# A change to a kernel

A Trainium2 kernel in Tile. Each change is traced through the code before it is run; then its result is given, and at the end why.

## The inputs

From the reference program:

~~~python
D_MODEL = 1024
BATCH = 1
SEQ = 1024
DEPTH = 1
N_META = 16
CHUNK = 128
META_PAD = (-N_META) % CHUNK
RET_HEADS = 8
RET_DK = 64
RET_DV = 128
RET_QK_W = RET_HEADS * RET_DK
RET_V_W = RET_HEADS * RET_DV
MLA_HEADS = 8
MLA_Q_RANK = 384
MLA_KV_RANK = 256
MLA_NOPE = 64
MLA_ROPE = 32
MLA_DV = 64
MLA_QK = MLA_NOPE + MLA_ROPE
D_FF = ((-(-8 * D_MODEL // 3) + 255) // 256) * 256
ROPE_BASE = 10000.0
RMS_EPS = 1e-6
GN_EPS = 1e-5
SPLIT_SIZES = (RET_QK_W, RET_QK_W, RET_V_W, RET_V_W, MLA_Q_RANK, MLA_KV_RANK, MLA_ROPE, D_MODEL, D_MODEL)
SPLIT_IDX = tuple(int(s) for s in np.cumsum(SPLIT_SIZES)[:-1])
D_IN = int(sum(SPLIT_SIZES))
kernel_name = "hybrid_retention_mla_gated_encoder"
_drawn_inputs = setup_inputs
def setup_inputs(seed: int = 0) -> dict:
    key = jax.random.key(seed)
    ks = jax.random.split(key, 24)
    f32 = jnp.float32
    def nrm(k, shape, fan_in):
        return jax.random.normal(k, shape, f32) * (fan_in ** -0.5)
    def gain(k, shape):
        return 1.0 + 0.02 * jax.random.normal(k, shape, f32)
    h_idx = jnp.arange(RET_HEADS, dtype=f32)
    gamma = 1.0 - 2.0 ** (-5.0 - h_idx)
    decay_base = jnp.log(-jnp.log(gamma))
    return {
        'x': jax.random.normal(ks[0], (BATCH, SEQ, D_MODEL), f32),
        'meta_tokens': jax.random.normal(ks[1], (N_META, D_MODEL), f32),
        'norm_mix_w': gain(ks[2], (DEPTH, D_MODEL)),
        'w_in': nrm(ks[3], (DEPTH, D_MODEL, D_IN), D_MODEL),
        'ret_decay_fwd': decay_base[None] + 0.05 * jax.random.normal(ks[4], (DEPTH, RET_HEADS), f32),
        'ret_decay_bwd': decay_base[None] + 0.05 * jax.random.normal(ks[5], (DEPTH, RET_HEADS), f32),
        'ret_gn_w': gain(ks[6], (DEPTH, RET_V_W)),
        'w_ret_out': nrm(ks[7], (DEPTH, RET_V_W, D_MODEL), RET_V_W),
        'mla_q_norm_w': gain(ks[8], (DEPTH, MLA_Q_RANK)),
        'w_uq': nrm(ks[9], (DEPTH, MLA_Q_RANK, MLA_HEADS * MLA_QK), MLA_Q_RANK),
        'mla_kv_norm_w': gain(ks[10], (DEPTH, MLA_KV_RANK)),
        'w_uk': nrm(ks[11], (DEPTH, MLA_KV_RANK, MLA_HEADS * MLA_NOPE), MLA_KV_RANK),
        'w_uv': nrm(ks[12], (DEPTH, MLA_KV_RANK, MLA_HEADS * MLA_DV), MLA_KV_RANK),
        'w_mla_out': nrm(ks[13], (DEPTH, MLA_HEADS * MLA_DV, D_MODEL), MLA_HEADS * MLA_DV),
        'w_o': nrm(ks[14], (DEPTH, D_MODEL, D_MODEL), D_MODEL),
        'norm_ffn_w': gain(ks[15], (DEPTH, D_MODEL)),
        'w_ffn_gate': nrm(ks[16], (DEPTH, D_MODEL, D_FF), D_MODEL),
        'w_ffn_up': nrm(ks[17], (DEPTH, D_MODEL, D_FF), D_MODEL),
        'w_ffn_down': nrm(ks[18], (DEPTH, D_FF, D_MODEL), D_FF),
        'norm_final_w': gain(ks[19], (D_MODEL,)),
    }
def setup_inputs(seed=0):
    import zlib
    import numpy as np
    out = dict(_drawn_inputs(seed))
    spreads = {}
    factors = {'norm_mix_w': 3.718,
     'ret_gn_w': 7.971,
     'mla_q_norm_w': 8.0,
     'mla_kv_norm_w': 8.0,
     'norm_ffn_w': 12.805,
     'norm_final_w': 8.057}
    for name, (base, spread) in spreads.items():
        noise = np.random.default_rng([zlib.crc32(name.encode()), seed]).standard_normal(out[name].shape)
        drawn = base * np.exp(spread * noise) if base else spread * noise
        out[name] = __import__('jax').numpy.asarray(drawn.astype(out[name].dtype))
    for name, factor in factors.items():
        out[name] = (out[name] * factor).astype(out[name].dtype)
    return out
~~~

## The kernel

This version passes the check below. Parts that the changes do not touch are left out, as marked.

~~~python
from contextlib import ExitStack
import numpy as np
import concourse.bass as bass
import concourse.tile as tile
from concourse import mybir
from concourse.masks import make_identity
F32 = mybir.dt.float32
F32R = mybir.dt.float32r
AF = mybir.ActivationFunctionType
ALU = mybir.AluOpType
AX = mybir.AxisListType
PSUM = bass.MemoryType.PSUM
DRAM = bass.MemoryType.DRAM
P = 128
NS, NT, NO = 3, 3, 2
D = 1024
S = 1024
NM = 16
L = S + NM
H = 8
KT = D // P
NB = S // P
EPS = 1e-6
GN_EPS = 1e-5
RCH = ((0, 512), (512, 512))
NAMES = ("11", "t2", "t3", "n1", "21", "t4", "22")
BANK = {"11": "a", "t2": "b", "t3": "c", "n1": "d", "21": "a", "t4": "c", "22": "d"}
QCH = ((0, 384), (384, 384), (768, 256))
ACH = ((0, 384), (384, 384), (768, 272))
LINE = 16
DQ, DG, DL = 3, 3, 4
O_AT = ((6, 1), (6, 2), (6, 3), (7, 0), (7, 1), (7, 2))
C_MIX, C_FFN, C_FIN, C_GN, C_QN, C_KVN = 0, 8, 16, 24, 32, 35
NCOL = 37
def build(nc, tc, A, out):
    top = ExitStack()
    pe, act, dve, pool = nc.tensor, nc.scalar, nc.vector, nc.gpsimd
    count = [0]
    def mk(pl, shape, tag, dt=F32):
        count[0] += 1
        name = f"{tag}_{count[0]}"
        n = int(np.prod(shape[1:]))
        if n % LINE == 0:
            return pl.tile(list(shape), dt, tag=tag, name=name)
        t = pl.tile([shape[0], -(-n // LINE) * LINE], dt, tag=tag, name=name)[:, :n]
        return t if len(shape) == 2 else t.rearrange("p (a b) -> p a b", b=shape[2])
    def fill(pl, n):
        pool.memset(mk(pl, (P, n), "fill"), 0.0)
    def sb(ctx, name, bufs=1, side=None, space=None):
        kw = {"reuse_waits": "tile"}
        if side:
            kw["side"] = side
        if space is not None:
            kw["space"] = space
            if space == DRAM:
                kw = {"space": space}
        return ctx.enter_context(tc.tile_pool(name=name, bufs=bufs, **kw))
    load = nc.sync.dma_start
    store = nc.sync.dma_start
    def f(t):
        return t.bitcast(F32)
    cp = sb(top, "const")
    dram = sb(top, "scratch", space=DRAM)
    warm = mk(cp, (P, 1), "warm")
    pool.memset(warm, 0.0)
    act.activation(warm, warm, AF.Exp)
    ident = mk(cp, (P, P), "ident")
    make_identity(nc, ident)
    ones = mk(cp, (P, 1), "ones")
    pool.memset(ones, 1.0)
    eps_c = mk(cp, (P, 1), "eps")
    pool.memset(eps_c, EPS)
    gneps_c = mk(cp, (P, 1), "gneps")
    pool.memset(gneps_c, GN_EPS)
    cols = mk(cp, (P, NCOL), "cols")
    load(cols, A["cols"])
    rstd = mk(cp, (P, NB + 1), "rstd")
    rst2 = mk(cp, (P, NB + 1), "rst2")
    sq_c = mk(cp, (P, NB + 1), "sq_c")
    skv_c = mk(cp, (P, NB + 1), "skv_c")
    z_d = mk(dram, (4, 8, P, 512), "z_d")
    r_d = mk(dram, (KT, P, S), "r_d")
    s_d = mk(dram, (KT, P, S), "s_d")
    g_d = mk(dram, (KT, P, S), "g_d")
    rg_d = mk(dram, (H, P, S), "rg_d")
    v_d = mk(dram, (H, P, S), "v_d")
    vm_d = mk(dram, (H, NM, P), "vm_d")
    km_d = mk(dram, (2, NM, 256), "km_d")
    qk_d = mk(dram, (2, 4, P, S), "qk_d")
    t_d = mk(dram, (16, P, P), "t_d")
    cq_d = mk(dram, (3, 2, P, S), "cq_d")
    ckv_d = mk(dram, (2, 2, P, L), "ckv_d")
    o_d = mk(dram, (4, P, S), "o_d")
    l_d = mk(dram, (H, NB, P), "l_d")
    h_d = mk(dram, (KT, 2, P, 512), "h_d")
    f_d = mk(dram, (11, 7, P, 512), "f_d")
    def column(c):
        return cols[:, c : c + 1]
    def weights(pl, src, n, tag="w", rawpool=None):
        raw = mk(rawpool or pl, (P, n), tag + "r")
        load(raw, src)
        hi = mk(pl, (P, n), tag + "h", F32R)
        lo = mk(pl, (P, n), tag + "l", F32R)
        act.copy(hi, raw)
        dve.tensor_sub(lo, raw, f(hi))
        return hi, lo
    def mm3(ps, sh, sl, mh, ml, start, stop):
        pe.matmul(ps, sh, mh, start=start, stop=False)
        pe.matmul(ps, sh, ml, start=False, stop=False)
        pe.matmul(ps, sl, mh, start=False, stop=stop)
    def gemm(ps, w, xs, kt, lo, n):
        wh, wl = w
        for k in range(kt):
            ks = slice(k * P, (k + 1) * P)
            xh, xl = xs[k]
            mm3(ps, wh[:, ks], wl[:, ks], xh[:, lo : lo + n], xl[:, lo : lo + n], k == 0, k == kt - 1)
    def slot(pl, dt=F32):
        return mk(pl, (P, 512), "slot", dt)
    def split(t, ph, plo):
        hi, lo = slot(ph, F32R), slot(plo, F32R)
        act.copy(hi, t)
        dve.tensor_sub(lo, t, f(hi))
        return hi, lo
    def token_sums(ps, sq, lo, blocks):
        for b in blocks:
            n = P if b < NB else NM
            pe.matmul(ps[:n, b : b + 1], sq[:, b * P - lo : b * P - lo + n], ones, start=True, stop=True)
    def both(fn, blocks):
        fn(P, slice(blocks[0], min(blocks[-1] + 1, NB)))
        if blocks[-1] == NB:
            fn(NM, slice(NB, NB + 1))
    def spread(pspool, tag, dst, col, blocks, lo=0):
        for g in range(0, len(blocks), 4):
            bl = blocks[g : g + 4]
            ps = mk(pspool, (P, 512), tag)
            w = 0
            for b in bl:
                n = P if b < NB else NM
                pe.matmul(ps[:, w : w + n], col[:n, b : b + 1].broadcast_to([n, P]), ident[:n, :n], start=True, stop=True)
                w += n
            s0 = bl[0] * P - lo
            done = act.copy(dst[:, s0 : s0 + w], ps[:, :w])
        return done
    def seven(pools, srcs, blocks, meta=None):
        wr, ws, wh_, wl_, pm_ = pools
        nq = len(blocks)
        n = nq * P
        a11, a21, a22, a12 = [slot(wr)[:, :n] for _ in range(4)]
        for i, t in enumerate((a11, a21, a22, a12)):
            load(t, srcs[i])
        s1, s2 = [slot(ws)[:, :n] for _ in range(2)]
        pool.tensor_add(s1, a21, a22)
        pool.tensor_sub(s2, s1, a11)
        pool.tensor_sub(a21, a21, a11)
        side = {"11": a11, "t2": s2, "t3": a21, "n1": s1, "21": a12, "t4": a22, "22": s2}
        banks, w, begun = {}, {}, []
        def prod(b, qs=range(nq)):
            k = BANK[b]
            begins = k not in banks
            if begins:
                banks[k] = mk(pm_, (P, 512), "mm")
            ps = banks[k]
            if not len(qs):
                return ps
            if b not in w:
                if b == "22":
                    pool.tensor_sub(s2, s2, a12)
                hi, low = slot(wh_, F32R)[:, :n], slot(wl_, F32R)[:, :n]
                act.copy(hi, side[b])
                dve.tensor_sub(low, side[b], f(hi))
                w[b] = hi, low
            wh, wl = w[b]
            for q in qs:
                ks = slice(q * P, q * P + P)
                xh, xl = blocks[q][b]
                for i, (sw, sx) in enumerate(((wh, xh), (wh, xl), (wl, xh))):
                    pe.matmul(ps, sw[:, ks], sx, start=begins and q == qs[0] and i == 0,
                              stop=q == nq - 1 and i == 2, skip_group_check=True)
                if meta and b in meta[1]:
                    c, stat = meta[1][b]
                    for sw in (wh, wl):
                        pe.matmul(meta[0][:48, c : c + P], stat[q], sw[:, ks], start=not begun,
                                  stop=False, skip_group_check=True)
                        begun.append(1)
            return ps
        return prod
    def seven_out(prod, pl, post, rest=None):
        rest = rest or {}
        r = [rest.get(b, range(4)) for b in NAMES]
        e, v = slot(pl), slot(pl)
        act.copy(e, prod("11", r[0]))
        dve.tensor_add(e, prod("t2", r[1]), e)
        dve.tensor_add(v, prod("t3", r[2]), e)
        dve.tensor_sub(v, v, prod("n1", r[3]))
        post("22", v)
        post("11", prod("21"))
        t = slot(pl)
        dve.tensor_add(t, prod("t4"), e)
        post("21", t)
        dve.tensor_sub(e, e, prod("22"))
        post("12", e)
    def half(name):
        return slice(0, 512) if name[1] == "1" else slice(512, 1024)
    right, right2 = ExitStack(), ExitStack()
    edge = sb(top, "edge", side="right").tile([P, 8], F32, tag="edge", name="edge")
    pool.memset(edge, 0.0)
    with ExitStack() as c1:
        rfill = sb(right, "rfill", 1, side="right")
        fill(rfill, 32)
        mid = ExitStack()
        bta = sb(mid, "tokens_a", 4, side="right")
        mp = sb(mid, "misc", 1, side="right")
        btb = sb(c1, "tokens_b", 4)
        wr1, ws1 = sb(c1, "w1r", 5), sb(c1, "w1s", 2)
        wh1, wl1 = sb(c1, "w1h", 3), sb(c1, "w1l", 3)
        cr = sb(c1, "c1", 6)
        pm = sb(c1, "ps_mm", 4, space=PSUM)
        pc = sb(c1, "ps_core", 4, space=PSUM)
        w7 = (wr1, ws1, wh1, wl1, pm)
        rstd_b = mk(mp, (P, L), "rstd_b")
        um = mk(mp, (P, KT, 48), "um", F32R)
        umd = mk(mp, (P, 4, 48), "umd", F32R)
        places = [bta]
        def block(nm):
            pl = places[0] if nm in ("11", "t2") else btb
            return [mk(pl, (P, 512), t + nm, F32R) for t in "hl"]
        def bsplit(nm, t):
            hi, lo = block(nm)
            act.copy(hi, t)
            dve.tensor_sub(lo, t, f(hi))
            return hi, lo
        def bscale(nm, t, col):
            hi, lo = block(nm)
            act.mul(hi, t, col)
            dve.scalar_tensor_tensor(lo, t, col, f(hi), ALU.mult, ALU.subtract)
            return hi, lo
        def win(i):
            return [A["w_in"][i, b] for b in range(4)]
        def side_copy(name, t):
            if name != "11":
                return t
            g = slot(cr)
            act.copy(g, t)
            return g
        def rg_post(j):
            def post(name, t):
                store(rg_d[2 * j + int(name[0]) - 1, :, half(name)], side_copy(name, t))
            return post
        def rest_out(group, pl):
            for prod, e, post in group:
                dve.tensor_add(e, prod("t2"), e)
            vs = [slot(pl) for _ in group]
            for (prod, e, post), v in zip(group, vs):
                dve.tensor_sub(v, e, prod("n1"))
            for (prod, e, post), v in zip(group, vs):
                dve.tensor_add(v, prod("t3"), v)
                post("22", v)
            for prod, e, post in group:
                t = slot(pl)
                dve.tensor_add(t, prod("t4"), e)
                post("21", t)
            for prod, e, post in group:
                dve.tensor_sub(e, e, prod("22"))
                post("12", e)
        U = [{} for _ in range(4)]
        cc, a1 = ExitStack(), ExitStack()
        tb = sb(cc, "tables")
        hold = sb(a1, "hold", 3)
        with ExitStack() as c2:
            xp, wf, wb = sb(c2, "x", 16), sb(c2, "wfirst", 2), sb(c2, "wfirst_r", 3)
            def xload(k, c):
                t = slot(xp)
                load(t, A["xT"][k, :, c * 512 : c * 512 + 512])
                return t
            def col(k):
                return column(C_MIX + k)
            def wfirst(src, ph, plo):
                raw = slot(wr1)
                load(raw, src)
                return split(raw, ph, plo)
            def products(ps, w, b, q, begins):
                ks = slice(q * P, q * P + P)
                for i, (sw, sx) in enumerate(((w[0], U[q][b][0]), (w[0], U[q][b][1]), (w[1], U[q][b][0]))):
                    pe.matmul(ps, sw[:, ks], sx, start=begins and i == 0, stop=q == 3 and i == 2, skip_group_check=True)
            banks = [mk(pm, (P, 512), "mm") for _ in range(4)]
            x11, x21, wa11, es = [], [], [], []
            for i in range(4):
                x11.append(xload(2 * i, 0))
                wa11.append(wfirst(win(i)[0], wf if i == 3 else wh1, wf if i == 3 else wl1))
                U[i]["11"] = bscale("11", x11[i], col(2 * i))
                for q in range(i):
                    products(banks[i], wa11[i], "11", q, q == 0)
                for j in range(i + 1):
                    products(banks[j], wa11[j], "11", i, i == 0)
            for i in range(4):
                es.append(slot(hold if i < 3 else cr))
                act.copy(es[i], banks[i])
                x21.append(xload(2 * i + 1, 0))
                U[i]["21"] = bscale("21", x21[i], col(2 * i + 1))
            x12, x22, made = [], [], []
            def second(q):
                w1, w2 = col(2 * q), col(2 * q + 1)
                x12.append(xload(2 * q, 1))
                x22.append(xload(2 * q + 1, 1))
                dve.tensor_sub(x11[q], x11[q], x12[q])
                act.mul(x22[q], x22[q], w2)
                U[q]["n1"] = bscale("n1", x11[q], w1)
                dve.scalar_tensor_tensor(x11[q], x11[q], w1, x22[q], ALU.mult, ALU.add)
                hi, lo = U[q]["t2"] = block("t2")
                made[:] = act.copy(hi, x11[q]), dve.tensor_sub(lo, x11[q], f(hi))
            for i in range(4):
                w = wfirst(win(i)[3], wh1, wl1)
                for q in range(4):
                    products(banks[i], w, "21", q, False)
                rg_post(i)("11", banks[i])
                if i in (1, 2):
                    second(2 * i - 2)
                    second(2 * i - 1)
            xm = slot(cr)[:, : KT * NM].rearrange("p (k t) -> p k t", t=NM)
            load(xm, A["xm"].rearrange("p (k t) -> p k t", t=NM))
            dve.tensor_mul(xm, xm, cols[:, C_MIX : C_MIX + KT].unsqueeze(2).broadcast_to([P, KT, NM]))
            xd = slot(cr)[:, : 4 * NM].rearrange("p (k t) -> p k t", t=NM)
            x4 = xm.rearrange("p (q a) t -> p q a t", a=2)
            dve.tensor_sub(xd, x4[:, :, 1, :], x4[:, :, 0, :])
            for dst, src in ((um, xm), (umd, xd)):
                pool.memset(f(dst), 0.0)
                act.copy(dst[:, :, 0:NM], src)
                dve.tensor_sub(dst[:, :, 32:48], src, f(dst)[:, :, 0:NM])
            with tc.issue_after(made[0].ins), tc.issue_after(made[1].ins):
                for q in range(4):
                    dve.scalar_tensor_tensor(x12[q], x12[q], col(2 * q), x22[q], ALU.mult, ALU.subtract)
                    hi, lo = U[q]["t3"] = block("t3")
                    made[:] = act.copy(hi, x12[q]), dve.tensor_sub(lo, x12[q], f(hi))
            with tc.issue_after(made[0].ins), tc.issue_after(made[1].ins):
                for q in range(4):
                    dve.scalar_tensor_tensor(x21[q], x21[q], col(2 * q + 1), x11[q], ALU.mult, ALU.subtract)
                    U[q]["t4"] = bsplit("t4", x21[q])
                for q in range(4):
                    U[q]["22"] = bsplit("22", x22[q])
            rest_out([(seven(w7, win(0), U), es[0], rg_post(0)),
                      (seven((wb, wf, wh1, wl1, pc), win(1), U), es[1], rg_post(1))], cr)
        ume = [um[:, 2 * q, :] for q in range(4)]
        umo = [um[:, 2 * q + 1, :] for q in range(4)]
        umx = [umd[:, q, :] for q in range(4)]
        M1 = {"11": (0, ume), "21": (0, umo)}
        M2 = {"n1": (P, ume), "t4": (P, umx)}
        def meta_sum(ps, lo, n):
            t = slot(cr)[:NM, :n]
            act.copy(t, ps[32:48, lo : lo + n])
            dve.tensor_add(t, ps[0:NM, lo : lo + n], t)
            return t
        dec = mk(tb, (P, 2 * H), "dec")
        kwf, kwb, kwm, gch = [mk(tb, (P, H), t) for t in ("kwf", "kwb", "kwm", "gch")]
        rt = sb(a1, "rope")
        cosf, sinf = mk(rt, (P, S), "cosf"), mk(rt, (P, S), "sinf")
        tm = mk(rt, (NM, 2, 64), "tm")
        ss = [mk(rt, (P, 512), f"ss{c}") for c in range(2)]
        ssm = mk(rt, (P, NM), "ssm")
        xl, sr = sb(a1, "xl", 6), sb(a1, "swap", 3)
        load(cosf, A["cR"])
        load(sinf, A["sR"])
        load(tm, A["tR"].rearrange("t (a c) -> t a c", a=2))
        def squares(c):
            for k in range(KT):
                t = slot(xl)
                load(t, A["xT"][k, :, c * 512 : c * 512 + 512])
                if k == 0:
                    act.square(ss[c], t)
                else:
                    act.square(t, t)
                    pool.tensor_add(ss[c], ss[c], t)
        def input_norm():
            t = slot(xl)[:, : KT * NM]
            load(t, A["xm"])
            act.square(t, t)
            dve.tensor_reduce(ssm, t.rearrange("p (k t) -> p t k", t=NM), axis=AX.X, op=ALU.add)
            ps = mk(pc, (P, 512), "mm")
            for b in range(NB):
                pe.matmul(ps[:, b : b + 1], ss[b // 4][:, (b % 4) * P : (b % 4) * P + P], ones, start=True, stop=True)
            pe.matmul(ps[:NM, NB : NB + 1], ssm, ones, start=True, stop=True)
            def fin(n, bs):
                act.activation(rst2[:n, bs], ps[:n, bs], AF.Sqrt, bias=eps_c[:n], scale=1.0 / D)
                dve.reciprocal(rstd[:n, bs], rst2[:n, bs])
                dve.tensor_mul(rst2[:n, bs], rstd[:n, bs], rstd[:n, bs])
            both(fin, range(NB + 1))
            spread(pc, "mm", rstd_b, rstd, list(range(NB + 1)))
            for c in range(2):
                for t in (cosf, sinf):
                    dve.tensor_mul(t[:, c * 512 : c * 512 + 512], t[:, c * 512 : c * 512 + 512], rstd_b[:, c * 512 : c * 512 + 512])
        def decays():
            idx = slot(xl)
            load(idx, A["idx"][:, : 4 * P])
            idc = mk(rt, (P, 3), "idc")
            load(idc, A["idx"][:, 4 * P :])
            load(dec, A["dec"].broadcast_to([P, 2 * H]))
            act.activation(dec, dec, AF.Exp)
            dve.tensor_scalar(dec, dec, -1.0, None, ALU.mult)
            ip, im = idx[:, 0:P], idx[:, P : 2 * P]
            rowf, rowb = idx[:, 2 * P : 3 * P], idx[:, 3 * P : 4 * P]
            dts = [slot(xl) for _ in range(2)]
            for h in range(H):
                lf, lb = dec[:, h : h + 1], dec[:, H + h : H + h + 1]
                t = dts[h // 4][:, (h % 4) * P : (h % 4) * P + P]
                dve.tensor_scalar(t, ip, lf, None, ALU.mult)
                dve.scalar_tensor_tensor(t, im, lb, t, ALU.mult, ALU.add)
                act.activation(t, t, AF.Exp)
                store(t_d[h], t)
            tts = [slot(xl), slot(sr)]
            for h in range(H):
                hs = slice((h % 2) * 64, (h % 2) * 64 + 64)
                for t, row, o in ((tts[0], rowf, 0), (tts[1], rowb, H)):
                    c = slice((h // 2) * P, (h // 2) * P + P)
                    act.activation(t[hs, c], row[hs], AF.Exp, scale=dec[hs, o + h : o + h + 1])
            for p in range(4):
                for i in range(2):
                    store(t_d[8 + 4 * i + p], tts[i][:, p * P : p * P + P])
            for t, i, o, n in ((kwf, 0, 0, P), (kwb, 1, H, P), (kwm, 2, 0, NM)):
                dve.tensor_scalar(t[:n], dec[:n, o : o + H], idc[:n, i : i + 1], None, ALU.mult)
                act.activation(t[:n], t[:n], AF.Exp)
            act.activation(gch[0:64], dec[0:64, 0:H], AF.Exp, scale=float(P))
            act.activation(gch[64:128], dec[64:128, H : 2 * H], AF.Exp, scale=float(P))
        def project_v(j):
            ps = mk(pc, (P, 512), "mm")
            def post(name, t):
                g = side_copy(name, t)
                pt = mk(pc, (P, 512), "mm")
                for i in range(4):
                    pe.transpose(pt[:, i * P : i * P + P], g[:, i * P : i * P + P], ident)
                vv = slot(cr)
                act.copy(vv, pt)
                store(v_d[2 * j + int(name[0]) - 1, :, half(name)], vv)
            seven_out(seven(w7, win(4 + j), U, (ps, M1 | M2)), cr, post)
            t = meta_sum(ps, 0, 256)
            for h in range(2):
                store(vm_d[2 * j + h], t[:, h * P : h * P + P])
        def project_rope(j, key):
            def post(name, t):
                cs = half(name)
                sw = slot(sr)
                for a, b in ((0, 32), (32, 0), (64, 96), (96, 64)):
                    act.copy(sw[a : a + 32], t[b : b + 32])
                g = slot(cr) if name == "11" else t
                if key:
                    dve.scalar_tensor_tensor(g, t, 0.125, cosf[:, cs], ALU.mult, ALU.mult)
                    dve.scalar_tensor_tensor(sw, sw, 0.125, sinf[:, cs], ALU.mult, ALU.mult)
                else:
                    dve.tensor_mul(g, t, cosf[:, cs])
                    dve.tensor_mul(sw, sw, sinf[:, cs])
                pool.tensor_add(g, g, sw)
                if key:
                    pool.tensor_mul(g, g, rstd_b[:, cs])
                store(qk_d[int(key), 2 * j + int(name[0]) - 1, :, cs], g)
            ps = mk(pc, (P, 512), "mm") if key else None
            seven_out(seven(w7, win((10 if key else 8) + j), U, (ps, M1 | M2) if key else None), cr, post)
            if key:
                x = meta_sum(ps, 0, 256).rearrange("t (h c) -> t h c", c=64)
                y = slot(cr)[:NM, :256].rearrange("t (h c) -> t h c", c=64)
                def table(i, lo, n):
                    return tm[:, i : i + 1, lo : lo + n].broadcast_to([NM, 4, n])
                dve.tensor_mul(y[:, :, 0:32], x[:, :, 32:64], table(1, 0, 32))
                dve.tensor_mul(y[:, :, 32:64], x[:, :, 0:32], table(1, 32, 32))
                dve.tensor_mul(x, x, table(0, 0, 64))
                dve.tensor_add(x, x, y)
                dve.tensor_scalar(x, x, rst2[:NM, NB : NB + 1], 0.125, ALU.mult, ALU.mult)
                store(km_d[j], x.rearrange("t h c -> t (h c)"))
        rest_out([(seven(w7, win(2), U), es[2], rg_post(2))], cr)
        squares(0)
        rest_out([(seven(w7, win(3), U), es[3], rg_post(3))], cr)
        squares(1)
        for j in range(4):
            project_v(j)
            if j == 0:
                input_norm()
                decays()
        for j in range(2):
            project_rope(j, False)
            project_rope(j, True)
        a1.close()
        cw = sb(cc, "core", 1)
        ay = sb(cc, "ay", 6)
        lss = mk(cw, (P, L), "lss")
        def core_pair(p):
            rq, rk = mk(cw, (P, S), "rq"), mk(cw, (P, S), "rk")
            load(rk, qk_d[1, p])
            load(rq, qk_d[0, p])
            kw = mk(cw, (P, NB, 2, P), "kw")
            km = mk(cw, (NM, 2, 64), "km")
            tf, tbk = mk(cw, (P, P), "tf"), mk(cw, (P, P), "tbk")
            load(tf, t_d[8 + p])
            load(tbk, t_d[12 + p])
            for g in range(2):
                ps = mk(pc, (P, 512), "mm").rearrange("p (c i) -> p c i", i=P)
                for c in range(4):
                    pe.transpose(ps[:, c, :], rk[:, (4 * g + c) * P : (4 * g + c + 1) * P], ident)
                for h in range(2):
                    hh = 2 * p + h
                    src = ps[:, :, h * 64 : h * 64 + 64]
                    act.mul(kw[:, 4 * g : 4 * g + 4, h, 0:64], src, kwf[:, hh : hh + 1])
                    dve.tensor_scalar(kw[:, 4 * g : 4 * g + 4, h, 64:128], src, kwb[:, hh : hh + 1], None, ALU.mult)
            load(km, km_d[p // 2, :, (p % 2) * P : (p % 2) * P + P].rearrange("t (h c) -> t h c", c=64))
            for h in range(2):
                act.mul(km[:, h, :], km[:, h, :], kwm[:NM, 2 * p + h : 2 * p + h + 1])
            return rq, rk, kw, km, tf, tbk
        def core(p, h, rq, rk, kw, km, tf, tbk):
# ... lines 505 to 524 left out
            st = mk(cw, (P, NB, P), "st")
            u0 = mk(pc, (P, 512), "mm")
            pe.matmul(u0[:64, :P], km[:, h, :], vm, start=True, stop=True)
            act.copy(st[0:64, 0, :], u0[:64, :P])
            pool.memset(st[64:128, NB - 1, :], 0.0)
            ups = [mk(pc, (P, 512), "mm").rearrange("p (c i) -> p c i", i=P) for g in range(2)]
            for c in range(NB):
                pe.matmul(ups[c // 4][:, c % 4, :], kw[:, c, h, :], v[:, c, :], start=True, stop=True)
            g64f, g64b = gch[0:64, hh : hh + 1], gch[64:128, hh : hh + 1]
            for c in range(NB - 1):
# ... lines 535 to 540 left out
            for g in range(2):
                y = mk(pc, (P, 512), "mm").rearrange("p (c i) -> p c i", i=P)
                for c in range(4):
                    b = 4 * g + c
                    pe.matmul(y[:, c, :], aa[g][:, c, :], v[:, b, :], start=True, stop=False)
                    pe.matmul(y[:, c, :], qw[:, b, :], st[:, b, :], start=False, stop=True)
                ys.append(y)
            bn = mk(cw, (P, NB, 6), "bn")
            mv = mk(cw, (P, NB, 2), "mv")
            sd = mk(cw, (P, NB), "sd")
            for c in range(NB):
                dve.bn_stats(bn[:, c, :], ys[c // 4][:, c % 4, :])
                dve.bn_aggr(mv[:, c, :], bn[:, c, :])
            act.activation(sd, mv[:, :, 1], AF.Sqrt, bias=gneps_c)
            dve.reciprocal(sd, sd)
            for g in range(2):
                cs = slice(g * 512, g * 512 + 512)
                sil = slot(ay)
                load(sil, rg_d[hh, :, cs])
                pool.tensor_mul(sil, sil, rstd_b[:, cs])
                act.activation(sil, sil, AF.Silu)
                yn = slot(ay).rearrange("p (c i) -> p c i", i=P)
                for c in range(4):
                    b = 4 * g + c
                    dve.tensor_scalar(yn[:, c, :], ys[g][:, c, :], mv[:, b, 0:1], sd[:, b : b + 1], ALU.subtract, ALU.mult)
                yt = mk(pc, (P, 512), "mm")
                for c in range(4):
                    pe.transpose(yt[:, c * P : c * P + P], yn[:, c, :], ident)
                dve.scalar_tensor_tensor(sil, yt, column(C_GN + hh), sil, ALU.mult, ALU.mult)
                store(z_d[p, (0, 7, 4, 6)[2 * h + g]], sil)
        def z_sums(p):
            n1, t3, t2, t4 = [slot(ay) for _ in range(4)]
            for t, i in ((n1, 0), (t3, 7), (t2, 6), (t4, 4)):
                load(t, z_d[p, i])
            pool.tensor_sub(n1, n1, t3)
            pool.tensor_sub(t3, t3, t2)
            pool.tensor_add(t2, t2, n1)
            pool.tensor_sub(t4, t4, t2)
            for t, i in ((n1, 3), (t3, 2), (t2, 1), (t4, 5)):
                store(z_d[p, i], t)
        def gate_post(dst, m0):
            def post(name, t):
                cs = half(name)
                g = slot(cr) if name == "11" else t
                (dve if name == "11" else pool).tensor_mul(g, t, rstd_b[:, cs])
                act.activation(g, g, AF.Sigmoid)
                store(dst[m0 + int(name[0]) - 1, :, cs], g)
            return post
        kr_d = [mk(dram, (48, L), f"kr{j}") for j in range(2)]
        def latent_part(t, c, dst, col, first):
            n = c.stop - c.start
            hi = slot(cr, F32R)[:, :n]
            act.mul(hi, t, col)
            if first:
                act.square(lss[:, c], t)
            else:
# ... lines 597 to 602 left out
            store(dst[1][:, c], lo)
        def latent_norm(col, nk, post, blocks):
            ps = mk(pc, (P, 512), "mm")
            token_sums(ps, lss, 0, blocks)
            def fin(n, bs):
                dve.scalar_tensor_tensor(col[:n, bs], ps[:n, bs], 1.0 / (nk * P), rst2[:n, bs], ALU.mult, ALU.mult)
                act.activation(col[:n, bs], col[:n, bs], AF.Sqrt, bias=eps_c[:n])
                dve.reciprocal(col[:n, bs], col[:n, bs])
                dve.scalar_tensor_tensor(col[:n, bs], col[:n, bs], post, rstd[:n, bs], ALU.mult, ALU.mult)
            both(fin, blocks)
# ... lines 613 to 628 left out
        tail = slice(S, L)
        def project_kv():
            ps = mk(pc, (P, 512), "mm")
            def post(name, t):
                k = int(name[0]) - 1
                latent_part(t, half(name), ckv_d[k], column(C_KVN + k), name in ("11", "22"))
            seven_out(seven(w7, win(20), U, (ps, M1 | M2)), cr, post)
            t = meta_sum(ps, 0, 256)
            pt = mk(pc, (P, 512), "mm")
            for k in range(2):
                pe.transpose(pt[:, k * NM : k * NM + NM], t[:, k * P : k * P + P], ident[:NM, :NM])
                latent_part(pt[:, k * NM : k * NM + NM], tail, ckv_d[k], column(C_KVN + k), k == 0)
            latent_norm(skv_c, 2, 1.0, range(NB + 1))
        def project_q():
            def post(name, t):
                k = int(name[0]) - 1
                latent_part(t, half(name), cq_d[k], column(C_QN + k), name in ("11", "22"))
            seven_out(seven(w7, win(21), U), cr, post)
        def project_key():
            ps = mk(pc, (P, 512), "mm")
            def post(name, t):
                if name[0] == "1":
                    latent_part(t, half(name), cq_d[2], column(C_QN + 2), False)
                else:
                    shared_key(t[:48], half(name))
            seven_out(seven(w7, win(22), U, (ps, M2)), cr, post)
            t = meta_sum(ps, P, 48)
            pt = mk(pc, (P, 512), "mm")
            pe.transpose(pt[:48, :NM], t, ident[:NM, :NM])
            ks = slot(cr)[:48, :NM]
            act.copy(ks, pt[:48, :NM])
            shared_key(ks, tail)
            latent_norm(sq_c, 3, 96.0**-0.5, range(NB))
        def project_gates(i):
            seven_out(seven(w7, win(12 + i), U), cr, gate_post(g_d if i < 4 else s_d, 2 * (i % 4)))
        fillers = [lambda i=i: project_gates(i) for i in range(8)]
        fillers[6:6] = [project_q, project_key, project_kv]
        for p in range(4):
            t = core_pair(p)
            for h in range(2):
                core(p, h, *t)
                if 2 * p + h != 1:
                    fillers.pop(0)()
            z_sums(p)
        while len(fillers) > 2:
            fillers.pop(0)()
        cc.close()
        places[0] = sb(c1, "z_a", 4)
        zx = ExitStack()
        zr = sb(zx, "z_raw", 4)
        Z = [{} for _ in range(4)]
        def z_split(nm):
            for q in range(4):
                raw = slot(zr)
                load(raw, z_d[q, NAMES.index(nm)])
                Z[q][nm] = bsplit(nm, raw)
        z_split("11")
        fillers.pop(0)()
        z_split("t2")
        fillers.pop(0)()
        for nm in NAMES[2:]:
            z_split(nm)
        zx.close()
        mid.close()
        issued = []
        def ret_post(j):
            def post(name, t):
                m, cs = 2 * j + int(name[0]) - 1, half(name)
                g = slot(cr)
                load(g, g_d[m, :, cs])
                dve.tensor_mul(g, t, g)
                issued.append(store(r_d[m, :, cs], g))
            return post
        def ret_out(j):
            seven_out(seven(w7, A["w_ro"][j], Z), cr, ret_post(j))
        ret_out(0)
        ret_out(1)
        ap = sb(right, "latent", 1, side="right")
        cq = [(mk(ap, (P, S), f"cqh{k}", F32R), mk(ap, (P, S), f"cql{k}", F32R)) for k in range(3)]
        ckv = [tuple(mk(ap, (P, 1152), f"ck{j}{k}", F32R)[:, :L] for j in "hl") for k in range(2)]
        for i, (dst, src) in enumerate([(t, cq_d[k][j]) for k in range(3) for j, t in enumerate(cq[k])] + [
                (t, ckv_d[k][j]) for k in range(2) for j, t in enumerate(ckv[k])]):
            with tc.issue_after(issued[1 + i * 3 // 5].ins):
                load(f(dst), src)
        swp = sb(right, "skv", 1, side="right")
        skv_b = mk(swp, (P, L), "skv_b")
        fill(swp, 112)
        wa = sb(right, "wa", 1, side="right")
        spread(pc, "mm", skv_b, skv_c, list(range(NB + 1)))
        qr_d = [[mk(dram, (P, S), f"qr{i}{j}") for j in range(2)] for i in range(2)]
        wx = []
        for i in range(2):
            raw = slot(cr)[:, :384]
            load(raw, A["w_uq"][4 + i])
            hi = mk(wa, (P, 384), ("qh", "qr")[i], F32R)
            low = slot(cr, F32R)[:, :384] if i else mk(wa, (P, 384), "ql", F32R)
            act.copy(hi, raw)
            dve.tensor_sub(low, raw, f(hi))
            wx.append((hi, low))
        ret_out(2)
        last = seven(w7, A["w_ro"][3], Z)
        for lo, n in RCH:
            c = slice(lo, lo + n)
            cm, sm = slot(cr), slot(cr)
            load(cm, A["cM"][:, c])
            load(sm, A["sM"][:, c])
            xx = []
            for i in range(2):
                ps = mk(pc, (P, 512), "mm")
                gemm(ps, wx[i], cq, 3, lo, n)
                xx.append(ps)
            for i in range(2):
                ta, tb_ = slot(cr), slot(cr)
                dve.tensor_mul(ta, xx[i], cm)
                dve.tensor_mul(tb_, xx[1 - i], sm)
                (pool.tensor_add if i else pool.tensor_sub)(ta, ta, tb_)
                hi = slot(cr, F32R)
                act.copy(hi, ta)
                dve.tensor_sub(ta, ta, f(hi))
                store(qr_d[i][0][:, c], f(hi))
                store(qr_d[i][1][:, c], ta)
        seven_out(last, cr, ret_post(3))
    with ExitStack() as c1:
        qk = sb(c1, "qk", 3)
        vp = sb(c1, "v", 1)
        vt = mk(vp, (P, NB + 1, H, P), "vt", F32R)
        pool.memset(f(vt)[0:48, NB], 0.0)
        ps_s = sb(c1, "ps_s", NS, space=PSUM)
        ps_t = sb(c1, "ps_t", NT, space=PSUM)
        ps_o = sb(c1, "ps_o", NO, space=PSUM)
        w2 = sb(c1, "att2", 2)
        w4 = sb(c1, "att4", 4)
        qk_t = {}
        def heads_begin(p):
# ... lines 763 to 775 left out
        def heads_k(p, wk, lo, n):
            c = slice(lo, lo + n)
            ps = mk(*((ps_o, (P, 512), "o") if p else (ps_t, (P, 512), "t")))
            gemm(ps[:, :n], wk, ckv, 2, lo, n)
            for h in range(2):
                k = qk_t[2 * p + h][1]
                hs = slice(64 * h, 64 * h + 64)
                kf = mk(w2, (64, 384), "kf")
                dve.tensor_mul(kf[:, :n], ps[hs, :n], skv_b[hs, c])
                act.copy(k[0][0:64, c], kf[:, :n])
                pool.tensor_sub(k[1][0:64, c], kf[:, :n], f(k[0])[0:64, c])
        def heads_q(p, wq, lo, n):
# ... lines 788 to 814 left out
        def turn(pr, s, pt):
            for g in range(2):
                tp = mk(ps_t, (P, 4, P), "t")
                for i in range(4):
                    b = 4 * g + i
                    pe.transpose(tp[:, i, :], pr[:, b * P : (b + 1) * P], ident)
                d = (slice(None), slice(4 * g, 4 * g + 4), slice(s * P, (s + 1) * P))
                act.copy(pt[0][d], tp)
                dve.tensor_sub(pt[1][d], tp, f(pt[0])[d])
        def turn_meta(prs, pt):
            tm = mk(ps_t, (P, 4, P), "t")
            for s in range(2):
                pe.transpose(tm[:NM, s, :], prs[s][:, S:L], ident)
            tmf = tm[:NM, 0:2, :].rearrange("p s i -> p (s i)")
            pool.memset(f(pt[0])[0:48, NB, :], 0.0)
            act.copy(pt[0][:NM, NB, :], tmf)
            dve.tensor_sub(pt[0][32:48, NB, :], tmf, f(pt[0])[:NM, NB, :])
        def inverse(hh, qc, sums):
            sm = mk(w4, (P, 2), "sm")
            dve.reciprocal(sm, sums)
            tp = mk(ps_t, (P, 4, P), "t")
            pe.transpose(tp[:2, 0, :], sm, ident)
            rr = mk(w4, (2, P), "rr")
            act.copy(rr, tp[:2, 0, :])
            store(l_d[hh, 2 * qc : 2 * qc + 2], rr)
            lb = mk(w4, (64, 256), "lb")
            load(lb, l_d[hh, 2 * qc : 2 * qc + 2].rearrange("b i -> (b i)").unsqueeze(0).broadcast_to([64, 256]))
            return lb
# ... lines 843 to 860 left out
        for lo, n in ACH:
            heads_k(0, w0[1], lo, n)
        for lo, n in QCH:
# ... lines 864 to 866 left out
        def soft(unit, s):
            hh, qc = unit
            if s == 0:
                sums_t[unit] = mk(w4, (P, 2), "sums")
            return softmax(hh, 2 * qc + s, s, sums_t[unit])
# ... lines 872 to 889 left out
        def mix(what):
            if what:
                hh, qc, pt = what
                mix_values(hh, qc, pt, lb_t[hh, qc])
# ... lines 894 to 932 left out
    with ExitStack() as c1:
# ... lines 934 to 941 left out
        pm = sb(c1, "ps_mm3", 7, space=PSUM)
        pr_ = sb(c1, "ps_r3", 1, space=PSUM)
        def wsplit(t):
            return split(t, wh3, wl3)
        def pieces(src, n):
            w = []
            for lo in range(0, n, 512):
                c = min(512, n - lo)
                raw = slot(wr3)
                load(raw[:, :c], src[:, lo : lo + c])
                hi, low = slot(wh3, F32R), slot(wl3, F32R)
                act.copy(hi[:, :c], raw[:, :c])
                dve.tensor_sub(low[:, :c], raw[:, :c], f(hi)[:, :c])
                w.append((hi, low))
            return w
        def gemm_p(ps, w, xs, kt, c, cols=slice(0, 512)):
            for k in range(kt):
                wh, wl = w[k // 4]
                ks = slice((k % 4) * P, (k % 4) * P + P)
                xh, xl = xs[k][c]
                mm3(ps, wh[:, ks], wl[:, ks], xh[:, cols], xl[:, cols], k == 0, k == kt - 1)
        o = [o_s[2 * k : 2 * k + 2] for k in range(3)]
        o.append([split(o3[c], bt, bt) for c in range(2)])
# ... lines 965 to 1036 left out
        w7 = (wr3, ws3, wh3, wl3, pm)
        for j in range(11):
            sil = {}
            def gate_post(name, t):
                cs = slice(0, 512) if name[1] == "1" else slice(512, 1024)
                if name == "11":
                    g = slot(xr)
                    dve.tensor_mul(g, t, rs2_b[:, cs])
                else:
                    g = t
                    pool.tensor_mul(g, g, rs2_b[:, cs])
                act.activation(g, g, AF.Silu)
                pool.tensor_mul(g, g, rs2_b[:, cs])
                sil[name] = g
            def up_post(name, t):
                g = sil[name]
                dve.tensor_mul(g, t, g)
# ... lines 1054 to 1078 left out
        w7 = (wr3, ws3, wh3, wl3, pm)
# ... lines 1080 to 1113 left out
        def finish(lo, n):
            c, cs = lo // 512, slice(lo % 512, lo % 512 + n)
            rb = rs2_b[:, lo : lo + n]
            for i in range(KT):
                hm = acc[i][c][:, cs]
                (pool if i in (2, 5, 7) else dve).tensor_mul(hm, hm, rb)
                store(out[i, :, lo : lo + n], hm)
# ... lines 1121 to 1130 left out
        for m, lo, n in [(m, *e) for e in ((0, 512), (512, 256), (768, 256)) for m in range(KT)]:
# ... lines 1132 to 1157 left out
def _tiles(w):
    k, m = w.shape
    return w.reshape(k // P, P, m // P, P).transpose(2, 1, 0, 3).reshape(m // P, P, k)
def _quads(w):
    k, m = w.shape
    t = w.reshape(k // 256, 2, P, m // 256, 2, P).transpose(3, 1, 4, 2, 0, 5).reshape(m // 256, 4, P, k // 2)
    return t[:, [0, 1, 3, 2]]
def host_arrays(inp):
# ... lines 1166 to 1192 left out
    pos = np.concatenate([np.arange(NM, L), np.arange(NM)]).astype(np.float32)
    def rot(half):
        inv = np.float32(10000.0) ** (-np.arange(half, dtype=np.float32) / np.float32(half))
        ang = inv.astype(np.float32)[:, None] * pos[None, :]
        return np.cos(ang).astype(np.float32), np.sin(ang).astype(np.float32)
# ... lines 1198 to 1202 left out
    a["cM"] = np.tile(c, (H, 1))
    a["sM"] = np.tile(s, (H, 1))
# ... lines 1205 to 1211 left out
def kernel(**inputs):
# ... lines 1213 to 1216 left out
    aps = {n: nc.dram_tensor("in_" + n, a.shape, mybir.dt.from_np(a.dtype), kind="ExternalInput").ap() for n, a in arrays.items()}
    out = nc.dram_tensor("out_y", (KT, P, S), F32, kind="ExternalOutput").ap()
# ... lines 1219 to 1224 left out
~~~

## The check

Each version is built for the chip and then run in the instruction-level simulator with its race detector on. The run must end, and the outputs must be finite and agree with the reference within bounds. A version can fail by a data race, a semaphore race, a deadlock, NaN or inf, wrong values, a read of memory that it has not written, or a refusal by the build. The simulator fills memory that was never written with NaN and refuses most reads of bytes that still belong to an earlier tile. Tile gives a tile its slot at its first write; tiles of one tag take their slots in the order in which the code first writes them, while other ready work may be reordered; a deadlock over slots is found when the kernel is built. The race detector takes semaphore waits and drains, with what follows from them, as order. Queue order serves between TensorE's matmuls and transposes, except in the row-tile case below; on another engine it does not order a compute instruction's write after an earlier compute instruction's read, whatever the distance. It also counts as data races, when nothing orders them, two engines on one PSUM bank and 32-partition quadrant, reads included; two matmuls from different row tiles of one tiling mode into one bank and quadrant; and two Pool instructions in which different Q7 cores both read or both write the same 16 partitions, the cores being counted from each operand's start partition. A wait on an engine's compute instruction covers its earlier compute instructions. Most reads of SBUF or PSUM bytes last written under another tensor's name are refused, padding included.

## Change 1, to the kernel above

~~~diff
--- before.py
+++ after.py
@@ -29,6 +29,7 @@
 ACH = ((0, 384), (384, 384), (768, 272))
 LINE = 16
 DQ, DG, DL = 3, 3, 4
+NP = 6
 O_AT = ((6, 1), (6, 2), (6, 3), (7, 0), (7, 1), (7, 2))
 C_MIX, C_FFN, C_FIN, C_GN, C_QN, C_KVN = 0, 8, 16, 24, 32, 35
 NCOL = 37
@@ -88,6 +89,8 @@
     km_d = mk(dram, (2, NM, 256), "km_d")
     qk_d = mk(dram, (2, 4, P, S), "qk_d")
     t_d = mk(dram, (16, P, P), "t_d")
+    n_d = mk(dram, (NB + 1, P), "n_d")
+    e_d = mk(dram, (NP - 4, P, 512), "e_d")
     cq_d = mk(dram, (3, 2, P, S), "cq_d")
     ckv_d = mk(dram, (2, 2, P, L), "ckv_d")
     o_d = mk(dram, (4, P, S), "o_d")
@@ -217,7 +220,6 @@
         pm = sb(c1, "ps_mm", 4, space=PSUM)
         pc = sb(c1, "ps_core", 4, space=PSUM)
         w7 = (wr1, ws1, wh1, wl1, pm)
-        rstd_b = mk(mp, (P, L), "rstd_b")
         um = mk(mp, (P, KT, 48), "um", F32R)
         umd = mk(mp, (P, 4, 48), "umd", F32R)
         places = [bta]
@@ -265,7 +267,7 @@
         U = [{} for _ in range(4)]
         cc, a1 = ExitStack(), ExitStack()
         tb = sb(cc, "tables")
-        hold = sb(a1, "hold", 3)
+        hold = sb(a1, "hold", NP - 1)
         with ExitStack() as c2:
             xp, wf, wb = sb(c2, "x", 16), sb(c2, "wfirst", 2), sb(c2, "wfirst_r", 3)
             def xload(k, c):
@@ -282,7 +284,12 @@
                 ks = slice(q * P, q * P + P)
                 for i, (sw, sx) in enumerate(((w[0], U[q][b][0]), (w[0], U[q][b][1]), (w[1], U[q][b][0]))):
                     pe.matmul(ps, sw[:, ks], sx, start=begins and i == 0, stop=q == 3 and i == 2, skip_group_check=True)
-            banks = [mk(pm, (P, 512), "mm") for _ in range(4)]
+            first = list(range(4)) + list(range(12, 12 + NP - 4))
+            def first_post(i):
+                if i < 4:
+                    return rg_post(i)
+                return lambda name, t: store(g_d[2 * (i - 4) + int(name[0]) - 1, :, half(name)], side_copy(name, t))
+            banks = [mk(pm if i < 4 else pc, (P, 512), "mm") for i in range(NP)]
             x11, x21, wa11, es = [], [], [], []
             for i in range(4):
                 x11.append(xload(2 * i, 0))
@@ -292,11 +299,6 @@
                     products(banks[i], wa11[i], "11", q, q == 0)
                 for j in range(i + 1):
                     products(banks[j], wa11[j], "11", i, i == 0)
-            for i in range(4):
-                es.append(slot(hold if i < 3 else cr))
-                act.copy(es[i], banks[i])
-                x21.append(xload(2 * i + 1, 0))
-                U[i]["21"] = bscale("21", x21[i], col(2 * i + 1))
             x12, x22, made = [], [], []
             def second(q):
                 w1, w2 = col(2 * q), col(2 * q + 1)
@@ -308,14 +310,26 @@
                 dve.scalar_tensor_tensor(x11[q], x11[q], w1, x22[q], ALU.mult, ALU.add)
                 hi, lo = U[q]["t2"] = block("t2")
                 made[:] = act.copy(hi, x11[q]), dve.tensor_sub(lo, x11[q], f(hi))
-            for i in range(4):
-                w = wfirst(win(i)[3], wh1, wl1)
+            for i in range(4, NP):
+                w = wfirst(win(first[i])[0], wh1, wl1)
+                for q in range(4):
+                    products(banks[i], w, "11", q, q == 0)
+            for i in range(NP):
+                es.append(slot(hold if i < NP - 1 else cr))
+                act.copy(es[i], banks[i])
+                if i < 4:
+                    x21.append(xload(2 * i + 1, 0))
+                    U[i]["21"] = bscale("21", x21[i], col(2 * i + 1))
+            for i in range(NP):
+                w = wfirst(win(first[i])[3], wh1, wl1)
                 for q in range(4):
                     products(banks[i], w, "21", q, False)
-                rg_post(i)("11", banks[i])
-                if i in (1, 2):
-                    second(2 * i - 2)
-                    second(2 * i - 1)
+                first_post(i)("11", banks[i])
+                if i in (0, 2):
+                    second(i)
+                    second(i + 1)
+            for i in range(4, NP):
+                store(e_d[i - 4], es[i])
             xm = slot(cr)[:, : KT * NM].rearrange("p (k t) -> p k t", t=NM)
             load(xm, A["xm"].rearrange("p (k t) -> p k t", t=NM))
             dve.tensor_mul(xm, xm, cols[:, C_MIX : C_MIX + KT].unsqueeze(2).broadcast_to([P, KT, NM]))
@@ -339,6 +353,7 @@
                     U[q]["22"] = bsplit("22", x22[q])
             rest_out([(seven(w7, win(0), U), es[0], rg_post(0)),
                       (seven((wb, wf, wh1, wl1, pc), win(1), U), es[1], rg_post(1))], cr)
+        rstd_b = mk(sb(mid, "factor", 1, side="right"), (P, L), "rstd_b")
         ume = [um[:, 2 * q, :] for q in range(4)]
         umo = [um[:, 2 * q + 1, :] for q in range(4)]
         umx = [umd[:, q, :] for q in range(4)]
@@ -419,6 +434,15 @@
                 act.activation(t[:n], t[:n], AF.Exp)
             act.activation(gch[0:64], dec[0:64, 0:H], AF.Exp, scale=float(P))
             act.activation(gch[64:128], dec[64:128, H : 2 * H], AF.Exp, scale=float(P))
+        def finish_gates(tiles):
+            for d, m, name, fn in tiles:
+                t = slot(xl)
+                load(t, d[m, :, half(name)])
+                dve.tensor_mul(t, t, rstd_b[:, half(name)])
+                act.activation(t, t, fn)
+                store(d[m, :, half(name)], t)
+        unfinished = [(rg_d, m, name, AF.Silu) for m in range(H) for name in ("11", "12")]
+        unfinished += [(g_d, m, name, AF.Sigmoid) for j in range(NP - 4) for m, name in ((2 * j, "11"), (2 * j + 1, "21"))]
         def project_v(j):
             ps = mk(pc, (P, 512), "mm")
             def post(name, t):
@@ -472,6 +496,8 @@
             if j == 0:
                 input_norm()
                 decays()
+            else:
+                finish_gates(unfinished[6 * j - 6 : 6 * j])
         for j in range(2):
             project_rope(j, False)
             project_rope(j, True)
@@ -557,8 +583,6 @@
                 cs = slice(g * 512, g * 512 + 512)
                 sil = slot(ay)
                 load(sil, rg_d[hh, :, cs])
-                pool.tensor_mul(sil, sil, rstd_b[:, cs])
-                act.activation(sil, sil, AF.Silu)
                 yn = slot(ay).rearrange("p (c i) -> p c i", i=P)
                 for c in range(4):
                     b = 4 * g + c
@@ -661,8 +685,13 @@
             latent_norm(sq_c, 3, 96.0**-0.5, range(NB))
         def project_gates(i):
             seven_out(seven(w7, win(12 + i), U), cr, gate_post(g_d if i < 4 else s_d, 2 * (i % 4)))
-        fillers = [lambda i=i: project_gates(i) for i in range(8)]
-        fillers[6:6] = [project_q, project_key, project_kv]
+        def rest_gates(i):
+            e = slot(cr)
+            load(e, e_d[i])
+            rest_out([(seven(w7, win(12 + i), U), e, gate_post(g_d, 2 * i))], cr)
+        gates = [lambda i=i: project_gates(i) for i in range(2, 8)]
+        rests = [lambda i=i: rest_gates(i) for i in range(2)]
+        fillers = gates[:4] + [rests[0], project_q, rests[1], project_key, project_kv] + gates[4:]
         for p in range(4):
             t = core_pair(p)
             for h in range(2):
@@ -714,7 +743,12 @@
         skv_b = mk(swp, (P, L), "skv_b")
         fill(swp, 112)
         wa = sb(right, "wa", 1, side="right")
-        spread(pc, "mm", skv_b, skv_c, list(range(NB + 1)))
+        row = mk(pc, (P, 512), "mm")
+        pe.transpose(row[: NB + 1, :P], skv_c, ident)
+        rowc = slot(cr)[: NB + 1, :P]
+        act.copy(rowc, row[: NB + 1, :P])
+        store(n_d, rowc)
+        load(skv_b, n_d.rearrange("b i -> (b i)")[:L].unsqueeze(0).broadcast_to([P, L]))
         qr_d = [[mk(dram, (P, S), f"qr{i}{j}") for j in range(2)] for i in range(2)]
         wx = []
         for i in range(2):
@@ -727,27 +761,27 @@
             wx.append((hi, low))
         ret_out(2)
         last = seven(w7, A["w_ro"][3], Z)
+        xx = {}
+        for lo, n in RCH:
+            for i in range(2):
+                xx[lo, i] = mk(pc, (P, 512), "mm")
+                gemm(xx[lo, i], wx[i], cq, 3, lo, n)
+        seven_out(last, cr, ret_post(3))
         for lo, n in RCH:
             c = slice(lo, lo + n)
             cm, sm = slot(cr), slot(cr)
             load(cm, A["cM"][:, c])
             load(sm, A["sM"][:, c])
-            xx = []
-            for i in range(2):
-                ps = mk(pc, (P, 512), "mm")
-                gemm(ps, wx[i], cq, 3, lo, n)
-                xx.append(ps)
             for i in range(2):
                 ta, tb_ = slot(cr), slot(cr)
-                dve.tensor_mul(ta, xx[i], cm)
-                dve.tensor_mul(tb_, xx[1 - i], sm)
+                dve.tensor_mul(ta, xx[lo, i], cm)
+                dve.tensor_mul(tb_, xx[lo, 1 - i], sm)
                 (pool.tensor_add if i else pool.tensor_sub)(ta, ta, tb_)
                 hi = slot(cr, F32R)
                 act.copy(hi, ta)
                 dve.tensor_sub(ta, ta, f(hi))
                 store(qr_d[i][0][:, c], f(hi))
                 store(qr_d[i][1][:, c], ta)
-        seven_out(last, cr, ret_post(3))
     with ExitStack() as c1:
         qk = sb(c1, "qk", 3)
         vp = sb(c1, "v", 1)
~~~

### Trace

1. Hunks in order.
- `NP = 6`: a constant.
- New DRAM tiles: `n_d` (9,128) and `e_d` (2,128,512).
- `rstd_b` leaves pool `misc`. It returns after the `c2` block in a right-side pool `factor` on `mid`.
- `hold` goes from 3 to 5 bufs.
- `first` = [0,1,2,3,12,13]. `first_post(i)` stores to `g_d` for i of 4 and 5. `banks` becomes four of `pm` plus two of `pc`.
- The copies to `es`, the `U[i]["21"]` scales and the "21" products move or run to 6. `second` is called at i of 0 and 2. `es[4]` and `es[5]` are stored to `e_d`.
- `finish_gates` and the list `unfinished` are new, called in the `project_v` loop.
- `core` loses its `rstd_b` multiply and Silu.
- `rest_gates` is new and the fillers are reordered.
- `skv_b` now comes from a transpose, `n_d` and a broadcast load.
- Four `xx` banks are computed before `seven_out(last, ...)`.

2. Space. `hold` adds 2 x 2048 = 4096 B, and `rstd_b` (1040 x 4 = 4160, padded) is absent while pool `x` is open, so that phase does not grow. After `c2` closes, `x`, `wfirst` and `wfirst_r` give back 32 + 4 + 6 = 42 KiB. The printed `rope`, `xl` and `swap` pools take about 8 + 0.5 + 4 + 12 + 6 KiB, and `factor` adds about 4. Even with all of them counted, that is under 42 KiB. `mid` closes `factor` before `misc` and `tokens_a`, so right-side stack order holds.

3. First banks. Do six accumulations fit? `pm` has 4 slots and `pc` has 4, of which 2 are used. For i=4, `wfirst(win(12)[0], wh1, wl1)` takes the slot of `wa11[0]`, whose last product (q=3) stands earlier in the code. Only i=0,1,2 used `wh1`; i=3 used `wf`. Each bank starts with q=0, i=0 and `start=True`, and the "21" products have `begins` False, so they add onto the set bits. `act.copy(es[i], banks[i])` reads between the two, and Tile orders the same bank. No cycle appears.

4. `cr` slots: `es[5]` takes one of 6. Each side copy of a "11" result is released by its store. `store(e_d[1], es[5])` then frees `es[5]` before `rest_out` needs slots. `x` holds x11, x21, x12 and x22, four each, 16 of 16. `second(0)`, `second(1)`, `second(2)` and `second(3)` cover every q once, each after x11's first scaling. This closes.

5. `finish_gates`, operands: `t` is an `xl` slot, loaded from DRAM, multiplied on VectorE, activated on ScalarE and stored, all legal. `rstd_b` is written by `spread` within `input_norm()` at j=0, before the calls at j=1,2,3. `xl` is recycled after each store.

6. Who wrote the bytes that it loads? The `rg_d` entries run over m 0..7 and names "11" and "12", which is both column halves. `first_post` writes the "11" quarters and `rest_out` writes "22", "21" and "12" for groups 0..3, all issued before the `project_v` loop. The 16 entries are covered.

7. The `g_d` entries: `((2 * j, "11"), (2 * j + 1, "21"))` with j of 0 and 1 gives (0,"11"), (1,"21"), (2,"11"), (3,"21"), list positions 16 to 19. Writers by then: `first_post(4)("11", ...)` stores `g_d[0, :, 0:512]`, and `first_post(5)` stores `g_d[2, :, 0:512]`. Nothing else stores to `g_d` before the `finish_gates` calls. Apart from the store in `finish_gates` itself, row 1 is written only by `rest_gates(0)` through `gate_post(g_d, 0)` with names "22" and "21", and it stands among the fillers, after `a1.close()`.

8. Calls: j=1 takes positions 0..5, j=2 takes 6..11 and j=3 takes 12..17. Position 17 is (g_d, 1, "21"). It executes `load(t, d[m, :, half(name)])` on `g_d[1, :, 0:512]`, since `half("21")` is 0:512. Those bytes have no earlier writer on any schedule, because the filler's store comes later in program order and is held behind this load. So the load fetches never-written DRAM, and the multiply and Sigmoid follow on it.

9. Positions 18 and 19 are never taken, as the slices stop at 18. `g_d[2, :, 0:512]` therefore keeps the raw gate without factor or Sigmoid, and `ret_post(1)` multiplies by it. That is a wrong value, met later.

10. `rest_gates(i)`: `e` is loaded from `e_d[i]`, stored earlier under that name. `rest_out` takes one `vs` and one `t`, within six `cr` slots. "t2", "n1", "t3", "t4" and "22" come from a fresh `seven`, and the "11" part is in `e`. This is sound.

11. `skv_b`: `pe.transpose(row[: NB + 1, :P], skv_c, ident)` reads all 128 partitions of 9 columns. `latent_norm` writes column 8 through `fin(NM, slice(NB, NB + 1))`, rows 0..15 only, and no printed memset covers rows 16..127. This is a second never-written read. `in.T @ identity` would spread NaN x 0 across row 8, though the Trainium skill does not say whether transpose mode passes values through. The later `[:L]` takes 8 x 128 + 16 elements, so with a pass-through the kept values would be clean, yet the read itself remains.

12. The `xx` reorder: four `pc` banks are held across `seven_out(last, ...)`, which uses `pm` only, and `ret_post` uses no PSUM. `row` is released by its copy. The `low` slot in `cr` for i=1 is finished by the gemms before `seven_out`. No cycle is seen.

13. Weighing: the earliest certain fault is the j=3 load of `g_d[1, :, 0:512]`, with no writer before it. The uninitialised rows of `skv_c` come later, then the unfinished `g_d[2]` quarter. With NaN fill the first could also be reported as NaN on the way. The forecast is a read of never-written memory.

Verdict before the run: it reads memory that it has not written, or goes out of bounds (chance of passing: 3 in 100).

### Result

The version produced NaN or inf.

~~~text
NonfiniteError: g_d_14_83 has 65536 nan elements, 100%
~~~

## Trying a fix

Steps 7 and 8 found it: the 65536 elements are 128 x 512, `g_d[1, :, 0:512]`, the "21" entry in `unfinished`. Only the "11" quarters need it. Dropping the "21" entries gives 16 + 2 = 18 and cures step 9. Step 11's unwritten `skv_c` rows need initial values.

~~~diff
--- before.py
+++ after.py
@@ -80,4 +80,5 @@
     sq_c = mk(cp, (P, NB + 1), "sq_c")
     skv_c = mk(cp, (P, NB + 1), "skv_c")
+    pool.memset(skv_c, 0.0)
     z_d = mk(dram, (4, 8, P, 512), "z_d")
     r_d = mk(dram, (KT, P, S), "r_d")
@@ -443,5 +444,5 @@
                 store(d[m, :, half(name)], t)
         unfinished = [(rg_d, m, name, AF.Silu) for m in range(H) for name in ("11", "12")]
-        unfinished += [(g_d, m, name, AF.Sigmoid) for j in range(NP - 4) for m, name in ((2 * j, "11"), (2 * j + 1, "21"))]
+        unfinished += [(g_d, 2 * j, "11", AF.Sigmoid) for j in range(NP - 4)]
         def project_v(j):
             ps = mk(pc, (P, 512), "mm")
~~~

Three calls of six now take exactly 18 tiles, each already stored, and `rest_gates` finishes the other quarters. The memset gives rows 16 to 127 of column 8 a zero before `latent_norm` writes its part, so the transpose reads only finite values. No tile is added. What remains is a fault hidden behind the first: something in left-out lines. The counts recounted above leave this unlikely. Chance of passing: 85 in 100.

The patched version passed the check.

The pass confirms that the two edits together leave no refused or nonfinite read, with values in bounds; the patched version was not run on a chip. It cures the list, giving up none of the change: all 18 entries are stored before the pass and all are taken. The memset was not tested alone, so its need is not proven. Turning only the written rows of column 8, apart from the other columns and with the copy and the store split to match, would be another place to mend.

## Why change 1 failed

The deciding rule, that memory never written holds NaN, comes from the check's description; the missing writer comes from the code. Before the change, `gate_post` stored each gate quarter already scaled and activated, and `ret_post` loaded it only after that. `spread` read `skv_c` through `col[:n, b : b + 1]`, so just the rows that `latent_norm` had written.

On a chip (not run) row 1's garbage would be overwritten by the later gate store. But the same line pushes `(g_d, 2, "11")` to position 18, which no slice reaches, so `ret_post(1)` would multiply by a raw gate: wrong values.

The trace in hindsight. The cause was right, but the kind of failure forecast was not: step 13 says "The forecast is a read of never-written memory", while the check reported nonfinite values. Step 13 had named NaN as the alternative report.

Step 8 decided the case, and its arithmetic holds, as does step 9's.

Step 11's second fault, rows 16 to 127 of column 8 in `skv_c`, was not reached by the failing run, and the patched version adds `pool.memset(skv_c, 0.0)`. Whether the transpose alone would have failed stays open.

Step 13 also has the code order of the two later faults reversed. `ret_out(1)`, whose `ret_post(1)` reads the raw `g_d[2, :, 0:512]`, stands in the code before the transpose that reads `skv_c`, though other ready work may be reordered.

To carry over. When a kernel adds an in-place DRAM finishing pass driven by a list, match every entry to a store issued before the call that takes it, and check that the call slices cover exactly the entries left raw. A 100% NaN count equal to one tile's elements points to a whole access without a writer.
